# A change to a kernel

A Trainium2 kernel in Tile. Each change is traced through the code before it is run; then its result is given, and at the end why.

## The inputs

From the reference program:

~~~python
D_MODEL = 1024
BATCH = 1
SEQ = 512
DEPTH = 2
GRID_W = 64
CTX_LEN = 256
N_EVEN = (DEPTH + 1) // 2
N_ODD = DEPTH // 2
LAST_EVEN = (DEPTH - 1) - (DEPTH - 1) % 2
EPS = 1e-6
N_MOD = 9
D_FF = 2816
A_HEADS = D_MODEL // 256
A_HEAD_DIM = 64
A_V_DIM = 2 * A_HEAD_DIM
A_WIDTH = A_HEADS * A_V_DIM
Q_BLOCK = 128
ROPE_BASE = 10000.0
ROPE_FREQS = A_HEAD_DIM // 4
B_GROUPS = D_MODEL // 256
B_GROUP_CH = 128
B_WIDTH = B_GROUPS * B_GROUP_CH
B_CHUNK = 128
Q_COLS = A_HEADS * 2 * A_HEAD_DIM
K_COLS = A_HEADS * 2 * A_HEAD_DIM
V_COLS = A_HEADS * A_V_DIM
Z_COLS = 2 * B_WIDTH
IN_COLS = Q_COLS + K_COLS + V_COLS + Z_COLS
MIX_WIDTH = A_WIDTH + B_WIDTH
C_GROUPS = 4
C_GROUP_CH = D_MODEL // C_GROUPS
kernel_name = "hybrid_diffattn_gmlp_fnet_macaron_dit"
_first_inputs = setup_inputs
_narrow_inputs = setup_inputs
~~~

The reference program's inputs, by name, type and shape:

~~~text
x: float32 [1, 512, 1024]
c: float32 [1, 1024]
ctx: float32 [1, 256, 1024]
c_ctx: float32 [1024]
ada_w: float32 [2, 1024, 9216]
ada_b: float32 [2, 9216]
ffn_w_gu: float32 [2, 2, 1024, 5632]
ffn_w_down: float32 [2, 2, 2816, 1024]
mix_w_in: float32 [1, 1024, 2560]
mix_w_out: float32 [1, 1024, 1024]
diff_lambda: float32 [1, 4, 64]
diff_subln_g: float32 [1, 128]
sgu_norm_g: float32 [1, 4, 128]
sgu_norm_b: float32 [1, 4, 128]
sgu_w: float32 [1, 4, 128, 128]
sgu_b: float32 [1, 4, 128]
fourier_w_out: float32 [1, 1024, 1024]
fourier_b_out: float32 [1, 1024]
final_norm_g: float32 [1024]
~~~

## The kernel

This version passes the check below.

~~~python
from contextlib import ExitStack, contextmanager
from functools import partial
import numpy as np
import concourse.bass as bass
import concourse.tile as tile
from concourse import mybir
from concourse._compat import with_exitstack
from concourse.masks import make_identity
F32 = mybir.dt.float32
F32R = mybir.dt.float32r
BF16 = mybir.dt.bfloat16
AF = mybir.ActivationFunctionType
ALU = mybir.AluOpType
AX = mybir.AxisListType
PSUM = bass.MemoryType.PSUM
P = 128
D = 1024
KD = D // P
T = 512
TC = 256
DFF = 2816
NJ = DFF // P
NMOD = 9
EPS = 1e-6
LAM_INIT = 0.2
SLOTS, TEMPS, WEIGHTS, KEPT = 56, 7, 3, 3
TAIL_FIRST, TAIL_SPLIT = 6, 4
NORM_AT, MOD_AT = 2, 3
DOWN_AT = (0, 0, 0, 0, 3, 0)
ADA0 = dict(early=4, late=4, first_down=2, down=1, ctx=1)
ADA1 = dict(begin=2, end=20, a=2.2, b=3)
FILL = (1.3, 0.5)
EXPAND_AT = (0, 1, 2, 5)
OUT_W_AT = (2, 2, 3, 4, 5, 6, 7, 7)
@with_exitstack
def kernel_body(ctx, tc, a):
    nc = tc.nc
    cpool = ctx.enter_context(tc.tile_pool(name="cpool", bufs=1))
    spool = ctx.enter_context(tc.tile_pool(name="spool", bufs=SLOTS))
    wpool = ctx.enter_context(tc.tile_pool(name="wpool", bufs=WEIGHTS))
    pairs = ctx.enter_context(tc.tile_pool(name="pairs", bufs=2, space=PSUM))
    singles = ctx.enter_context(tc.tile_pool(name="singles", bufs=4, space=PSUM))
    tpool_ = ctx.enter_context(tc.tile_pool(name="tpool_", bufs=TEMPS))
    def slot(shape, dtype, name):
        return spool.tile(shape, dtype, tag="s", name=name)
    def temp(shape, dtype, name):
        return tpool_.tile(shape, dtype, tag="t", name=name)
    ident = cpool.tile([P, P], F32, name="ident")
    make_identity(nc, ident)
    ones_d = cpool.tile([P, P], F32, name="ones_d")
    warm = cpool.tile([P, 1], F32, name="warm")
    ones_e = cpool.tile([P, P], F32, name="ones_e")
    nc.vector.memset(ones_d, 1.0 / D)
    nc.vector.memset(ones_e, 1.0 / P)
    eps_t = cpool.tile([P, 1], F32, name="eps_t")
    nc.vector.memset(eps_t, EPS)
    eps_p = cpool.tile([P, P], F32, name="eps_p")
    nc.vector.memset(eps_p, EPS)
    NV = 2 * 72 + 8 + 8 + 1
    vecs = cpool.tile([P, NV], F32, name="vecs")
    ab = [vecs[:, l * 72:(l + 1) * 72] for l in range(2)]
    fb = vecs[:, 144:152]
    fng = vecs[:, 152:160]
    subg = vecs[:, 160:161]
    modx = [cpool.tile([P, 72], F32, name=f"modx{l}") for l in range(2)]
    modc = cpool.tile([P, 40], F32, name="modc")
    lam = cpool.tile([P, 1], F32, name="lam")
    g08 = cpool.tile([P, 1], F32, name="g08")
    mfb = cpool.tile([P, 8], F32, name="mfb")
    uid = [0]
    def nm(s):
        uid[0] += 1
        return f"{s}_{uid[0]}"
    DVE, ACT, SP = mybir.EngineType.DVE, mybir.EngineType.Activation, mybir.EngineType.SP
    def mark(*engines):
        traced = nc.cur_bb.bb.instructions
        return [next(i for i in reversed(traced) if i.engine == e) for e in engines or (DVE, ACT)]
    @contextmanager
    def behind(last):
        with ExitStack() as st:
            for i in last or ():
                st.enter_context(tc.issue_after(i))
            yield
    fill_in = []
    def bank(name):
        if fill_in:
            return fill_in[0]
        return singles.tile([P, 512], F32, tag="ps", name=nm(name))
    def banks(name):
        return pairs.tile([P, 2, 512], F32, tag="pp", name=nm(name))
    def halves(n, name):
        return [t[:, q:q + 256] for t in [bank(name) for _ in range(n // 2)] for q in (0, 256)]
    def ends(q, k, nk):
        return k == 0 and q % 2 == 0, k == nk - 1 and q % 2 == 1
    def split(src, shape, mk, name):
        hi = mk(shape, F32R, nm(name + "h"))
        lo = mk(shape, F32R, nm(name + "l"))
        nc.scalar.copy(hi, src)
        nc.vector.tensor_tensor(lo, src, hi.bitcast(F32), ALU.subtract)
        return hi, lo
    def load_w(src, shape, keep=False, pin=None):
        n = int(np.prod(shape[1:]))
        if keep:
            assert n <= 512
            raw = wpool.tile([P, 512], F32, tag="rk", name=nm("rk"), bufs=KEPT)
            wl = slot([P, 512], F32R, nm("ws"))
            wh = slot([P, 512], F32R, nm("ws"))
        else:
            wl = wpool.tile([P, 1024], F32R, tag="wl", name=nm("wl"))
            wh = wpool.tile([P, 1024], F32R, tag="wh", name=nm("wh"))
            raw = wpool.tile([P, 1024], F32, tag="raw", name=nm("raw"))
        out = []
        for t in (raw, wh, wl):
            t = t[:, :n]
            if len(shape) == 3:
                t = t.rearrange("p (k c) -> p k c", k=shape[1])
            out.append(t)
        raw, wh, wl = out
        nc.sync.dma_start(raw, src)
        nc.scalar.copy(wh, raw)
        with behind(pin):
            nc.vector.tensor_tensor(wl, raw, wh.bitcast(F32), ALU.subtract)
        return wh, wl
    def mm3(ps, w, x, first, last):
        nc.tensor.matmul(ps, w[0], x[0], start=first, stop=False)
        nc.tensor.matmul(ps, w[1], x[0], start=False, stop=False)
        nc.tensor.matmul(ps, w[0], x[1], start=False, stop=last)
    def rsqrt(v, w, eps=EPS, mk=None):
        r0 = (mk or temp)([P, w], F32, nm("r0"))
        va = temp([P, w], F32, nm("va"))
        sq = temp([P, w], F32, nm("rq"))
        nc.scalar.activation(r0, v, AF.Abs_reciprocal_sqrt, bias=eps_t)
        nc.vector.tensor_scalar(va, v, eps, None, ALU.add)
        nc.scalar.activation(sq, r0, AF.Square)
        nc.vector.scalar_tensor_tensor(sq, sq, -0.5, va, ALU.mult, ALU.mult)
        nc.vector.scalar_tensor_tensor(r0, sq, 1.5, r0, ALU.add, ALU.mult)
        return r0
    class Norm:
        def __init__(self, w):
            self.w, self.acc, self.last = w, None, None
        def add(self, x, last=False):
            sq = temp([P, self.w], F32, nm("sq"))
            nc.scalar.activation(sq, x, AF.Square)
            if self.acc is None:
                self.acc = sq
                nc.scalar.activation(warm, sq[:, 0:1], AF.Abs_reciprocal_sqrt, bias=eps_t)
            elif last:
                self.last = sq
            else:
                nc.vector.tensor_tensor(self.acc, self.acc, sq, ALU.add)
        def rstd(self, mk=None):
            ps = bank("nps")[:, :self.w]
            if self.last is not None:
                nc.tensor.matmul(ps, ones_d, self.acc, start=True, stop=False)
                nc.tensor.matmul(ps, ones_d, self.last, start=False, stop=True)
            else:
                nc.tensor.matmul(ps, ones_d, self.acc, start=True, stop=True)
            self.r = rsqrt(ps, self.w, mk=mk)
    def modulated(x, r, scale1, shift, hi, lo, w):
        t = temp([P, w], F32, nm("mt"))
        nc.vector.scalar_tensor_tensor(t, x, scale1, r, ALU.mult, ALU.mult)
        nc.scalar.activation(hi, t, AF.Identity, bias=shift)
        nc.vector.scalar_tensor_tensor(lo, t, shift, hi.bitcast(F32), ALU.add, ALU.subtract)
    class Ada:
        def __init__(self, pool, loaded=True):
            self.pool = pool
            self.cb = pool.tile([P, D], F32, tag="cb", name=nm("cb"), bufs=1)
            if loaded:
                nc.sync.dma_start(self.cb, a["cb"])
                nc.scalar.activation(self.cb, self.cb, AF.Silu)
            self.ccb = None
        def ctx(self):
            self.ccb = self.pool.tile([P, D], F32, tag="ccb", name=nm("ccb"), bufs=1)
            nc.sync.dma_start(self.ccb, a["ccb"])
            nc.scalar.activation(self.ccb, self.ccb, AF.Silu)
        def load(self, l, i):
            w = self.pool.tile([P, D], F32, tag="aw", name=nm("aw"))
            nc.sync.dma_start(w, a["adaT"][l, i])
            return w
        def dot(self, w, out, c):
            junk = self.pool.tile([P, D], BF16, tag="junk", name=nm("junk"), bufs=1)
            nc.vector.scalar_tensor_tensor(junk, w, 1.0, c, ALU.mult, ALU.mult, accum_out=out)
        def one(self, l, i, with_c=False):
            w = self.load(l, i)
            self.dot(w, modx[l][:, i:i + 1], self.cb)
            if with_c:
                self.dot(w, modc[:, i:i + 1], self.ccb)
        def fin(self, dst, l, j, k=None):
            s = slice(8 * j, 8 * j + 8) if k is None else slice(8 * j + k, 8 * j + k + 1)
            one = 1.0 if j in (1, 4, 7) else 0.0
            nc.vector.scalar_tensor_tensor(dst[:, s], dst[:, s], one, ab[l][:, s], ALU.add, ALU.add)
            if j in (2, 8):
                nc.vector.tensor_scalar(dst[:, s], dst[:, s], 0.5, None, ALU.mult)
    def col(m, j, k):
        return m[:, 8 * j + k:8 * j + k + 1]
    xs = [cpool.tile([P, T], F32, name=f"x{k}") for k in range(KD)]
    def hpair(k):
        return (slot([P, T], F32R, nm(f"hh{k}")), slot([P, T], F32R, nm(f"hl{k}")))
    def hview(h, s):
        return (h[0][:, s], h[1][:, s])
    SEG = [slice(0, 256), slice(256, 512)]
    FULL = slice(0, T)
    def residual(ps, xt, gt):
        nc.vector.scalar_tensor_tensor(xt, ps, gt, xt, ALU.mult, ALU.add)
    def down(wsrc, k0, nk, outs, hook=None):
        for m in range(KD):
            w = load_w(wsrc(m, k0, nk), [P, nk, P])
            for xt, yt, gt, wd in outs:
                ps = bank("dps")[:, :wd]
                for i in range(nk):
                    mm3(ps, (w[0][:, i], w[1][:, i]), yt(k0 + i), i == 0, i == nk - 1)
                residual(ps, xt(m), gt(m))
            if hook is not None:
                hook(m)
    def tail_w(wsrc, k0, nk):
        return [load_w(wsrc(m, k0, nk), [P, nk, P], True) for m in range(KD)]
    calls = [0]
    def down_tails(ws, k0, nk, tails, first=None):
        pending = late = None
        norm_at = DOWN_AT[calls[0]]
        calls[0] += 1
        for ti, (xt, yt, gt, wd, (each, rstd, end)) in enumerate(tails):
            if first is not None and first[ti] is not None:
                first[ti](pending[0])
                pending[1](0, TAIL_FIRST)
                late = partial(pending[1], TAIL_FIRST, KD)
                pending = None
                if len(first) > len(tails):
                    first[-1]()
            if pending is not None:
                late = partial(pending[1], TAIL_SPLIT, KD)
            for m0 in (0, 4):
                if m0 and ti == len(tails) - 1:
                    for m in range(4, KD):
                        ps = (bank("dps") if m < 6 else banks("dps")[:, 0])[:, :wd]
                        for i in range(nk):
                            mm3(ps, (ws[m][0][:, i], ws[m][1][:, i]), yt(k0 + i), i == 0, i == nk - 1)
                        residual(ps, xt(m), gt(m))
                        each(m)
                    if late is not None:
                        late()
                    break
                ps = halves(4, "dps")
                for i in range(nk):
                    for q in range(4):
                        w = ws[m0 + q]
                        mm3(ps[q], (w[0][:, i], w[1][:, i]), yt(k0 + i), *ends(q, i, nk))
                    if m0 == 0 and i == norm_at and pending is not None:
                        pending[0]()
                for q in range(4):
                    residual(ps[q], xt(m0 + q), gt(m0 + q))
                for q in range(4):
                    each(m0 + q)
                if m0 == 0 and pending is not None:
                    pending[1](0, TAIL_SPLIT)
            else:
                if late is not None:
                    late()
            pending = (rstd, end)
        return pending
    def kept(src):
        ws = [load_w(src[:, b * 4:b * 4 + 4], [P, 4, P], True) for b in range(2)]
        return lambda k: (ws[k // 4][0][:, k % 4], ws[k // 4][1][:, k % 4])
    def first_w(l, i):
        return [kept(a["wgu"][2 * l + i, j, q]) for j in range(2) for q in range(2)]
    def ffn(l, i, h, gate, tails, chunks, mid=None, ctx=None, extra=None, start=None, w1=None, ahead=None, between=None):
        li = 2 * l + i
        acts, actc = {}, {}
        def evac(g, u, wd, hi, lo):
            s = temp([P, wd], F32, nm("sil"))
            nc.scalar.activation(s, g, AF.Silu)
            p = temp([P, wd], F32, nm("prod"))
            nc.vector.tensor_tensor(p, s, u, ALU.mult)
            nc.scalar.copy(hi, p)
            nc.vector.tensor_tensor(lo, p, hi.bitcast(F32), ALU.subtract)
        def act_tiles(j):
            if j not in acts:
                acts[j] = (slot([P, T], F32R, nm("ah")), slot([P, T], F32R, nm("al")))
            return acts[j]
        def gu_x(j, w, sg, hook=None):
            wd = sg.stop - sg.start
            g = bank("g")[:, :wd]
            u = bank("u")[:, :wd]
            for o, ww in ((g, w[0]), (u, w[1])):
                for k in range(KD):
                    mm3(o, ww(k), hview(h[k], sg), k == 0, k == KD - 1)
                    if hook is not None and o is u and k == NORM_AT:
                        hook()
            hi, lo = act_tiles(j)
            evac(g, u, wd, hi[:, sg], lo[:, sg])
        pins = []
        def at_mid(mid, k):
            if k == MOD_AT:
                mid[0]()
                mid[1]()
                pins.extend(mark())
        def gu_first(nj, sg, weights, before=None, after=None):
            wd = sg.stop - sg.start
            if wd == T:
                o = [bank("gu") for _ in range(4)] + [t[:, b] for t in (banks("gu"), banks("gu")) for b in range(2)]
            else:
                o = halves(2 * nj, "gu")
            for k in range(KD):
                if before is not None:
                    before(k)
                w = weights(k)
                for i, ps in enumerate(o):
                    mm3(ps, w(i), hview(h[k], sg), *(ends(i, k, KD) if wd < T else (k == 0, k == KD - 1)))
                if after is not None:
                    after(k)
            for j in range(nj):
                hi, lo = act_tiles(j)
                evac(o[2 * j], o[2 * j + 1], wd, hi[:, sg], lo[:, sg])
        def gu_c(j, w, hook=None):
            b = bank("gc").rearrange("p (a t) -> p a t", a=2)
            for i, ww in enumerate(w):
                for k in range(KD):
                    mm3(b[:, i], ww(k), hcv(k), k == 0, k == KD - 1)
                    if hook is not None and i == 1 and k == NORM_AT:
                        hook()
            t = slot([P, 2, TC], F32R, nm("ac"))
            actc[j] = t
            evac(b[:, 0], b[:, 1], TC, t[:, 0], t[:, 1])
        def wgu(j):
            out = []
            for q in range(2):
                w = load_w(a["wgu"][li, j, q], [P, KD, P])
                out.append(lambda k, w=w: (w[0][:, k], w[1][:, k]))
            return out
        def wsrc(m, k0, nk):
            return a["wdn"][li, m][:, k0:k0 + nk]
        def hcv(k):
            return ctx["h"][k][:, 0], ctx["h"][k][:, 1]
        def yc(k):
            return actc[k][:, 0], actc[k][:, 1]
        if start is not None:
            gu_first(4, FULL, *start)
            j1 = 4
        else:
            def weights(k):
                return lambda i: w1[i](k)
            gu_first(2, SEG[0], weights, after=lambda k: at_mid(mid, k))
            gu_first(2, SEG[1], weights)
            j1 = 2
        last = len(chunks) - 1
        for ci, (c0, cn) in enumerate(chunks):
            if ci == last:
                with behind(mark(DVE, ACT, SP) if li == 0 else None):
                    ws = tail_w(wsrc, c0, cn)
            for j in range(max(j1, c0), c0 + cn):
                with behind(pins if j < 4 else None):
                    w = wgu(j)
                if j == NJ - 1:
                    if ctx is not None:
                        gu_c(j, w)
                    gu_x(j, w, SEG[0])
                    first = [None] * (len(tails) - 1) + [partial(gu_x, j, w, SEG[1])]
                    if between is not None:
                        first.append(between)
                else:
                    gu_x(j, w, FULL)
                    if ctx is not None and ci > 0:
                        gu_c(j, w)
                    first = None
                if j == NJ - 3:
                    wn = ahead()
                if extra is not None:
                    extra(j)
            if ci < last:
                outs = [(lambda m: xs[m], lambda k: acts[k], gate, T)]
                if ctx is not None and ci > 0:
                    outs.append((cx, yc, ctx["gate"], TC))
                down(wsrc, c0, cn, outs, hook=None if extra is None else lambda m: extra(ci, m))
            if ctx is not None and ci == 1:
                for b0, bn in chunks[:1]:
                    for j in range(b0, b0 + bn):
                        gu_c(j, wgu(j))
                        extra(-1)
                    down(wsrc, b0, bn, [(cx, yc, ctx["gate"], TC)])
        tl = []
        for kind, aft in tails:
            if kind == "ctx":
                tl.append((cx, yc, ctx["gate"], TC, aft))
            else:
                tl.append((lambda m, sg=kind: xs[m][:, sg], lambda k, sg=kind: hview(acts[k], sg), gate,
                           kind.stop - kind.start, aft))
        return down_tails(ws, *chunks[-1], tl, first), wn
    def next_h(l, js, segs):
        h = []
        tails = []
        for sg in segs:
            wd = sg.stop - sg.start
            n = Norm(wd)
            def each(m, n=n, sg=sg):
                n.add(xs[m][:, sg])
            def rstd(n=n):
                n.rstd()
            def end(a=0, b=KD, n=n, sg=sg, wd=wd):
                if not h:
                    h.extend(hpair(k) for k in range(KD))
                for k in range(a, b):
                    hi, lo = hview(h[k], sg)
                    modulated(xs[k][:, sg], n.r, col(modx[l], js + 1, k), col(modx[l], js, k), hi, lo, wd)
            tails.append((sg, (each, rstd, end)))
        return h, tails
    rtok = cpool.tile([P, 4, 2], F32, name="rtok")
    def fourier_h(segs):
        h = []
        tails = []
        for sg in segs:
            n = Norm(256)
            def scaled(a=0, b=KD, sg=sg):
                if not h:
                    h.extend(hpair(k) for k in range(KD))
                for k in range(a, b):
                    hi, lo = hview(h[k], sg)
                    s1 = col(modx[1], 4, k)
                    nc.scalar.activation(hi, xs[k][:, sg], AF.Copy, scale=s1)
                    nc.vector.scalar_tensor_tensor(lo, xs[k][:, sg], s1, hi.bitcast(F32), ALU.mult, ALU.subtract)
            def each(m, n=n, sg=sg, scaled=scaled):
                n.add(xs[m][:, sg])
                if sg.start:
                    scaled(m, m + 1)
            def rstd(n=n, sg=sg):
                ps = bank("nps")[:, :4]
                for i in range(2):
                    nc.tensor.matmul(ps[:, 2 * i:2 * i + 2], n.acc[:, i * P:i * P + P], ones_d[:, 0:2], start=True, stop=True)
                r = rsqrt(ps, 4)
                t0 = sg.start // P
                nc.vector.tensor_copy(rtok[:, t0:t0 + 2], r.rearrange("p (t c) -> p t c", t=2))
            def end(a=0, b=KD, sg=sg, scaled=scaled):
                if not sg.start:
                    scaled(a, b)
            tails.append((sg, (each, rstd, end)))
        return h, tails
    st0 = ExitStack()
    apool = st0.enter_context(tc.tile_pool(name="apool", bufs=2))
    crow = wpool.tile([P, D], F32, tag="raw", name="crow")[0:1]
    nc.sync.dma_start(crow, a["cb"][0:1])
    for k in range(KD):
        nc.sync.dma_start(xs[k], a["xT"][:, k])
    nc.sync.dma_start(vecs, a["vecs"])
    nc.scalar.activation(crow, crow, AF.Silu)
    ada = Ada(apool, False)
    cps = []
    for b in range(2):
        cps.append(bank("cb"))
        nc.tensor.matmul(cps[b], ones_d[0:1], crow[:, b * 512:b * 512 + 512], start=True, stop=True)
    nc.scalar.activation(warm[0:1], crow[:, 0:1], AF.Abs_reciprocal_sqrt, bias=eps_t[0:1])
    ps = bank("nps")
    sqs = []
    for k in range(KD):
        sqs.append(slot([P, T], F32, nm("sq")))
        nc.scalar.activation(sqs[k], xs[k], AF.Square)
        for o, i in ((k - 1, k),) * (k % 2) + ((k - 3, k - 1),) * (k % 4 == 3):
            nc.vector.tensor_tensor(sqs[o], sqs[o], sqs[i], ALU.add)
        if k % 4 == 3:
            nc.tensor.matmul(ps, ones_d, sqs[k - 3], start=k == 3, stop=k == 7)
    for b in range(2):
        nc.scalar.activation(ada.cb[:, b * 512:b * 512 + 512], cps[b], AF.Copy, scale=float(D))
    pins = {"sums": mark()}
    r0 = rsqrt(ps, T)
    pins["norm"] = mark()
    h = [hpair(k) for k in range(KD)]
    def start(k):
        with behind(pins["sums"] if k == 0 else pins["h"] if k == 1 else None):
            for j in (1, 0):
                ada.one(0, 8 * j + k)
                ada.fin(modx[0], 0, j, k)
        modulated(xs[k], r0, col(modx[0], 1, k), col(modx[0], 0, k), h[k][0], h[k][1], T)
        if k == 0:
            pins["h"] = mark()
    def start_w(k):
        with behind(pins["norm"] if k == 0 else pins["h"] if k < 3 else None):
            w = load_w(a["w0"][k], [P, 8, P], pin=pins["h"][:1] if k == 0 else None)
        return lambda i: (w[0][:, i], w[1][:, i])
    cxt = [slot([P, 2, TC], F32, f"cx{k}") for k in range(KD // 2)]
    def cx(m):
        return cxt[m // 2][:, m % 2]
    hc1 = []
    def ctx_h(js, norm, out, ks=range(KD)):
        for k in ks:
            t = slot([P, 2, TC], F32R, nm("hc"))
            out.append(t)
            modulated(cx(k), norm.r, col(modc, js + 1, k), col(modc, js, k), t[:, 0], t[:, 1], TC)
    def modulation(l, j, k, x=True, c=False):
        w = ada.load(l, 8 * j + k)
        for on, dst, src, layer in ((x, modx[l], ada.cb, l), (c, modc, ada.ccb, 0)):
            if on:
                ada.dot(w, dst[:, 8 * j + k:8 * j + k + 1], src)
                ada.fin(dst, layer, j, k)
    nc1 = Norm(TC)
    def ctx_load():
        with behind(mark(SP)):
            for k in range(KD // 2):
                nc.sync.dma_start(cxt[k], a["cxT"][:, 2 * k:2 * k + 2])
            ada.ctx()
    def ctx_add(k):
        for q in range(2):
            nc1.add(cx(2 * k + q))
    def modulations(js, c):
        return [((1 + c) * 1.1, partial(modulation, 0, j, k, c=c)) for j in js for k in range(KD)]
    jobs = [(0, ctx_load)] + modulations([2], True)
    jobs += [(0.7, partial(ctx_add, k)) for k in range(KD // 2)]
    jobs.append((1, nc1.rstd))
    for k in range(KD):
        jobs += [(1.1, partial(modulation, 0, j, k, False, True)) for j in (1, 0)]
        jobs.append((0.8, partial(ctx_h, 0, nc1, hc1, [k])))
    rest = modulations([3, 4], True) + modulations([5, 6, 7, 8], False)
    jobs += rest
    budget = [0]
    def some(us):
        budget[0] += us
        while jobs and budget[0] >= jobs[0][0]:
            c, f = jobs.pop(0)
            budget[0] -= c
            with behind(mark(DVE, ACT, SP) if len(jobs) < len(rest) or not rest else None):
                f()
    def extra0(j, m=None):
        if j == 7 and m is None and len(jobs) > 90:
            while jobs[0][0] > 1.5 or not jobs[0][0]:
                jobs.pop(0)[1]()
        if m is None:
            some(ADA0["ctx"] if j < 0 else ADA0["early"] if j < 8 else ADA0["late"])
        else:
            some(ADA0["first_down"] if j == 0 else ADA0["down"])
        if j == 0 and m == KD - 1:
            while len(jobs) > len(rest):
                jobs.pop(0)[1]()
            budget[0] = 0
    h2, tails = next_h(0, 3, SEG)
    hc2 = []
    nctx = Norm(TC)
    tails.insert(0, ("ctx", (lambda m: nctx.add(cx(m)), lambda: nctx.rstd(slot), lambda a=0, b=KD: None)))
    srcs = [a["wk"][0], a["wq"][0], a["wu"][0], a["wu"][1]]
    ws = []
    def mix_w(n):
        while len(ws) < n:
            ws.append(kept(srcs[len(ws)]))
    mid, _ = ffn(0, 0, h, lambda m: col(modx[0], 2, m), tails, [(0, 8), (8, 5), (13, 5), (18, 4)],
              ctx={"h": hc1, "gate": lambda m: col(modc, 2, m)}, extra=extra0, start=(start_w, start), ahead=lambda: None,
              between=lambda: mix_w(4))
    some(999)
    st0.close()
    stq = ExitStack()
    qpool = stq.enter_context(tc.tile_pool(name="qpool", bufs=4))
    st1 = ExitStack()
    gpool = st1.enter_context(tc.tile_pool(name="gpool", bufs=1))
    lt = gpool.tile([P, 2, 64], F32, name="lt")
    ls = gpool.tile([P, 2], F32, name="ls")
    lamv = gpool.tile([P, 256], F32, name="lamv")
    nc.sync.dma_start(lamv, a["lam"])
    lv = lamv.rearrange("p (a b d) -> p a b d", a=2, b=2)
    nc.vector.tensor_tensor(lt, lv[:, :, 0], lv[:, :, 1], ALU.mult)
    nc.vector.tensor_reduce(ls, lt, AX.X, ALU.add)
    nc.scalar.activation(ls, ls, AF.Exp)
    nc.vector.tensor_tensor(lam, ls[:, 1:2], ls[:, 0:1], ALU.subtract)
    nc.vector.tensor_scalar(lam, lam, -LAM_INIT, None, ALU.add)
    nc.vector.tensor_scalar(g08, subg, 1.0 - LAM_INIT, None, ALU.mult)
    def token_major(wname, outs_x, outs_c, c0, pin=None, pre=(), hook=None):
        for kp in range(KD // 2):
            if kp < len(pre):
                w = pre[kp]
            else:
                with behind(pin):
                    w = load_w(a[wname][:, 2 * kp:2 * kp + 2, c0:c0 + 512], [P, 2, 512])
            for q in range(2):
                k = 2 * kp + q
                st = [(o, (h2[k][0][:, t * P:t * P + P], h2[k][1][:, t * P:t * P + P]))
                      for t, o in enumerate(outs_x)]
                st += [(o, (hc2[k][:, 0, t * P:t * P + P], hc2[k][:, 1, t * P:t * P + P]))
                       for t, o in enumerate(outs_c)]
                for o, s in st:
                    nc.tensor.matmul(o, s[0], w[0][:, q], start=k == 0, stop=False)
                    nc.tensor.matmul(o, s[0], w[1][:, q], start=False, stop=False)
                    nc.tensor.matmul(o, s[1], w[0][:, q], start=False, stop=k == KD - 1)
            if hook is not None:
                hook(kp)
    def rotated(f, later=False):
        sw = temp([P, T], F32, nm("qs"))
        for b in range(0, P, 64):
            nc.sync.dma_start(sw[b:b + 32], f[b + 32:b + 64])
            nc.sync.dma_start(sw[b + 32:b + 64], f[b:b + 32])
        nc.vector.tensor_tensor(f, f, rc, ALU.mult)
        nc.vector.tensor_tensor(sw, sw, rsn, ALU.mult)
        nc.vector.tensor_tensor(f, f, sw, ALU.add)
        if later:
            return f
        return split(f, [P, T], slot, "rot")
    def proj(w, x, width):
        ps = bank("pj")[:, :width]
        for k in range(KD):
            mm3(ps, w(k), x(k), k == 0, k == KD - 1)
        return ps
    def weights(src):
        w = load_w(src, [P, KD, P])
        return lambda k: (w[0][:, k], w[1][:, k])
    def ctx_keys(w):
        ctx_evac(proj(w, lambda k: (hc2[k][:, 0], hc2[k][:, 1]), TC))
    def ctx_evac(ps):
        if len(kc) % 2 == 0:
            kraw.append(slot([P, 2, TC], F32, nm("kraw")))
        nc.scalar.copy(kraw[-1][:, len(kc) % 2], ps)
        kc.append(None)
        if len(kc) % 2 == 0:
            kc[-1] = kc[-2] = split(kraw[-1], [P, 2, TC], slot, "kc") if len(kc) == 2 else kraw[-1]
    def key_evac(f, ps):
        nc.scalar.copy(f, ps)
    def query_evac(f, ps):
        nc.scalar.activation(f, ps, AF.Copy, scale=64 ** -0.5)
    def gelu_evac(f, ps):
        nc.scalar.activation(f, ps, AF.Gelu_apprx_tanh)
    qf, kf, kc, kraw = [], [], [], []
    mix_w(4)
    rc = gpool.tile([P, T], F32, name="rope_c")
    rsn = gpool.tile([P, T], F32, name="rope_s")
    nc.sync.dma_start(rc, a["rope_c"])
    nc.sync.dma_start(rsn, a["rope_s"])
    fs = [slot([P, T], F32, nm("qf")) for _ in ws]
    for si, sg in enumerate(SEG):
        o = halves(4, "pj")
        for k in range(KD):
            for q in range(4):
                mm3(o[q], ws[q](k), hview(h2[k], sg), *ends(q, k, KD))
            if si == 0 and k == 2:
                mid[0]()
                mid[1]()
                pin1 = mark()
        for f, ps, ev in zip(fs, o, (key_evac, query_evac, gelu_evac, gelu_evac)):
            ev(f[:, sg], ps)
    ctx_h(3, nctx, hc2)
    kf.append(rotated(fs[0]))
    qf.append(rotated(fs[1]))
    ut = fs[2:]
    ctx_keys(ws[0])
    ng = gpool.tile([P, 512], F32, name="ng")
    nb = gpool.tile([P, 512], F32, name="nb")
    nc.sync.dma_start(ng, a["sgu_g"])
    nc.sync.dma_start(nb, a["sgu_b"])
    sgub = slot([P, 4, P], F32, "sgub")
    nc.sync.dma_start(sgub, a["sgu_bias"].rearrange("p (g c) -> p g c", g=4))
    pv = [bank("vg") for _ in range(4)]
    token_major("wg", pv, [], 0, pin1)
    stats = gpool.tile([P, 16, 6], F32, name="stats")
    mv = gpool.tile([P, 16, 2], F32, name="mv")
    vgs = []
    for t in range(4):
        v = slot([P, 512], F32, nm("vg"))
        nc.scalar.activation(v, pv[t], AF.Gelu_apprx_tanh)
        vgs.append(v)
        for g in range(4):
            nc.vector.bn_stats(stats[:, 4 * t + g], v[:, g * P:g * P + P])
            nc.vector.bn_aggr(mv[:, 4 * t + g], stats[:, 4 * t + g])
    for g in range(2, 4):
        ps = proj(weights(a["wu"][g]), lambda k: h2[k], T)
        ut.append(slot([P, T], F32, f"ut{g}"))
        gelu_evac(ut[g], ps)
    rs = rsqrt(mv[:, :, 1], 16)
    vg = []
    for t in range(4):
        for g in range(4):
            i = 4 * t + g
            nc.vector.tensor_scalar(vgs[t][:, g * P:g * P + P], vgs[t][:, g * P:g * P + P],
                                    mv[:, i, 0:1], rs[:, i:i + 1], ALU.subtract, ALU.mult)
        nc.vector.tensor_tensor(vgs[t], vgs[t], ng, ALU.mult)
        nc.vector.tensor_tensor(vgs[t], vgs[t], nb, ALU.add)
        vg.append(split(vgs[t], [P, 512], slot, "vg"))
    yb = []
    def mixing():
        wsg = load_w(a["sgu_w"], [P, 4, P])
        for g in range(4):
            ps = bank("mx").rearrange("p (n c) -> p n c", n=4)
            s = slice(g * P, g * P + P)
            for n in range(4):
                nc.tensor.matmul(ps[:, n], vg[n][0][:, s], wsg[0][:, g], start=True, stop=False)
                nc.tensor.matmul(ps[:, n], vg[n][0][:, s], wsg[1][:, g], start=False, stop=False)
                nc.tensor.matmul(ps[:, n], vg[n][1][:, s], wsg[0][:, g], start=False, stop=True)
            y = slot([P, 4, P], F32, nm("yg"))
            nc.vector.tensor_tensor(y, ps, sgub[:, g].unsqueeze(1).to_broadcast([P, 4, P]), ALU.add)
            yv = y.rearrange("p n c -> p (n c)")
            nc.vector.tensor_tensor(yv, yv, ut[g], ALU.mult)
            yb.append(split(yv, [P, T], slot, "yb"))
    for hd in range(1, 4):
        w = weights(a["wk"][hd])
        f = (slot if hd > 1 else temp)([P, T], F32, nm("kf"))
        key_evac(f, proj(w, lambda k: h2[k], T))
        kf.append(rotated(f, hd > 1))
        ctx_keys(w)
        f = (slot if hd > 1 else temp)([P, T], F32, nm("qf"))
        query_evac(f, proj(weights(a["wq"][hd]), lambda k: h2[k], T))
        qf.append(rotated(f, hd > 1))
        if hd == 2:
            mixing()
    wv = [load_w(a["wv"][:, 2 * kp:2 * kp + 2], [P, 2, 512]) for kp in range(2)]
    queues = [nc.gpsimd, nc.sync]
    def rows(dst, b, src, m):
        queues.append(queues.pop(0))
        queues[1].dma_start(dst[64 * b:64 * b + 64].bitcast(F32), src[64 * m:64 * m + 64].bitcast(F32))
    qs, ks = [], []
    def expand(hd):
        q2, k2 = [], []
        if hd > 1:
            kf[hd] = split(kf[hd], [P, T], slot, "rot")
        if hd == 2:
            kc[2] = kc[3] = split(kc[2], [P, 2, TC], slot, "kc")
        if hd > 1:
            qf[hd] = split(qf[hd], [P, T], slot, "rot")
        c = [slot([P, 2, TC], F32R, nm("c2")) for _ in range(2)]
        for i in range(2):
            for m in range(2):
                for b in range(2):
                    rows(c[i][:, m], b, kc[hd][i][:, hd % 2], m)
        for m in range(2):
            k = [slot([P, T], F32R, nm("k2")) for _ in range(2)]
            for i in range(2):
                for b in range(2):
                    rows(k[i], b, kf[hd][i], m)
            k2.append((k, (c[0][:, m], c[1][:, m])))
        for m in range(2):
            q = qpool.tile([P, T], F32R, tag="q", name=nm("q2"))
            for b in range(2):
                rows(q, b, qf[hd][b], m)
            q2.append(q)
        qs.append(q2)
        ks.append(k2)
    def expansions(kp):
        if kp < 2:
            expand(kp)
    v3 = banks("v")
    pvx = [bank("v") for _ in range(4)] + [v3[:, 0], v3[:, 1]]
    token_major("wv", pvx[:4], pvx[4:], 0, pre=wv, hook=expansions)
    vt = [slot([P, 512], F32, nm("v")) for _ in pvx]
    for i, (t, p) in enumerate(zip(vt, pvx)):
        (nc.vector.tensor_copy if i % 2 else nc.scalar.copy)(t, p)
    st1.close()
    st2 = ExitStack()
    tpool = st2.enter_context(tc.tile_pool(name="tpool", bufs=2))
    o = bank("o")
    tps = [bank("tp").rearrange("p (k c) -> p k c", k=4) for _ in range(2)]
    fill_in.append(bank("fill"))
    ya = []
    e2 = []
    wtail = []
    def wo(m):
        return load_w(a["wo"][m][:, 0:4], [P, 4, P])
    def filler():
        w = wo(0)
        for m in range(KD):
            wn = wo(m + 1) if m + 1 < KD else None
            ps = bank("fl")
            for k in range(4):
                mm3(ps, (w[0][:, k], w[1][:, k]), yb[k], k == 0, k == 3)
                yield 0.65
            residual(ps, xs[m], col(modx[0], 5, m))
            for i in range(KD):
                if OUT_W_AT[i] == m:
                    with behind(mark()):
                        wtail.append(load_w(a["wo"][i][:, 4:8], [P, 4, P], True))
            yield -1
            w = wn
    todo = filler()
    debt = [0.0]
    def fill(us):
        debt[0] += us
        while debt[0] > 0:
            t = next(todo, None)
            if t is None or t < 0:
                return t is not None
            debt[0] -= t
    class Step:
        def __init__(self, hd, qt):
            self.hd, self.qt = hd, qt
        def scores(self):
            hd, cols = self.hd, slice(self.qt * P, self.qt * P + P)
            self.mx = [tpool.tile([P, 1], F32, tag=f"mx{m}", name=nm("mx")) for m in range(2)]
            self.sm = tpool.tile([P, 2], F32, tag="sm", name=nm("sm"))
            self.p = []
            sc = []
            for m in range(2):
                t = banks("sc").rearrange("p b n -> p (b n)")[:, :768]
                q = qs[hd][m][:, cols]
                kx, kctx = ks[hd][m]
                for i in range(2):
                    nc.tensor.matmul(t[:, 0:512], q, kx[i], start=i == 0, stop=i == 1)
                    nc.tensor.matmul(t[:, 512:768], q, kctx[i], start=i == 0, stop=i == 1)
                sc.append(t)
            for m in range(2):
                nc.vector.tensor_reduce(self.mx[m], sc[m], AX.X, ALU.max, negate=True)
            for m in range(2):
                p = tpool.tile([P, 768], F32, tag=f"p{m}", name=nm("p"), bufs=2)
                nc.scalar.activation(p, sc[m], AF.Exp, bias=self.mx[m],
                                     accum_out=self.sm[:, m:m + 1])
                self.p.append(p)
            sm = self.sm
            self.c = tpool.tile([P, 2], F32, tag="c", name=nm("c"))
            nc.vector.reciprocal(self.c[:, 0:1], sm[:, 1:2])
            nc.vector.scalar_tensor_tensor(self.c[:, 0:1], self.c[:, 0:1], sm[:, 0:1], lam, ALU.mult, ALU.mult)
            nc.vector.tensor_tensor(self.c[:, 1:2], sm[:, 0:1], sm[:, 0:1], ALU.mult)
            if self.qt == 0:
                e2.append(temp([P, 4, P], F32, nm("e2")))
            self.e2 = e2[-1]
            nc.scalar.activation(self.e2[:, self.qt], eps_p, AF.Copy, scale=self.c[:, 1:2])
        def difference(self):
            p = self.p
            nc.vector.scalar_tensor_tensor(p[0], p[1], self.c[:, 0:1], p[0], ALU.mult, ALU.add)
        def transposed(self, at, b, nk):
            tp = tps[b // 4]
            c = self.qt % 2 * P
            for kk in range(nk):
                nc.tensor.transpose(tp[:, kk], self.p[0][:, (b + kk) * P:(b + kk + 1) * P], ident)
            for i in range(0, nk, 2):
                if b == 0:
                    nc.scalar.copy(at[(b + i) // 2][:, :, c:c + P], tp[:, i:i + 2])
                else:
                    nc.vector.tensor_copy(at[(b + i) // 2][:, :, c:c + P], tp[:, i:i + 2])
    def head_norm(o, hd):
        sq = temp([P, T], F32, nm("osq"))
        nc.scalar.activation(sq, o, AF.Square)
        n = tps[1].rearrange("p k c -> p (k c)")
        nc.tensor.matmul(n, ones_e, sq, start=True, stop=False)
        for qt in range(4):
            nc.tensor.matmul(n[:, qt * P:qt * P + P], e2[hd][:, qt], ident, start=False, stop=qt == 3)
        r = temp([P, T], F32, nm("hr"))
        nc.scalar.activation(r, n, AF.Ln)
        nc.scalar.activation(r, r, AF.Exp, scale=-0.5)
        y = temp([P, T], F32, nm("ya"))
        va = temp([P, T], F32, nm("hv"))
        nc.scalar.activation(va, n, AF.Copy, scale=-0.5)
        nc.scalar.activation(sq, r, AF.Square)
        nc.vector.tensor_tensor(va, va, sq, ALU.mult)
        nc.vector.scalar_tensor_tensor(y, o, g08, r, ALU.mult, ALU.mult)
        nc.vector.scalar_tensor_tensor(y, va, 1.5, y, ALU.add, ALU.mult)
        ya.append(split(y, [P, T], slot, "ya"))
    steps = [Step(hd, qt) for hd in range(4) for qt in range(4)]
    tc.keep_in_program_order(nc.scalar.preload_act_table_set("natural_log_exp_and_others"))
    at = None
    def values(hd, half):
        es = slice(hd * P, hd * P + P)
        oh = o[:, half * 256:half * 256 + 256]
        for kk in range(6):
            nc.tensor.matmul(oh, vt[kk][:, es], at[kk // 2][:, kk % 2], start=kk == 0, stop=kk == 5)
        if half == 1:
            head_norm(o, hd)
    for s in range(len(steps) + 2):
        if s < len(steps):
            steps[s].scores()
            for hd in range(2, 4):
                if s == EXPAND_AT[hd]:
                    expand(hd)
        if 0 < s <= len(steps):
            steps[s - 1].difference()
        if s % 2 == 1 and s > 2:
            values((s - 3) // 4, (s - 3) % 4 // 2)
            fill(FILL[1])
        else:
            fill(FILL[0])
        if 0 < s <= len(steps):
            prev = steps[s - 1]
            if s % 2 == 1:
                at = [slot([P, 2, 256], F32, nm("at")) for _ in range(3)]
            prev.transposed(at, 0, 4)
            prev.transposed(at, 4, 2)
    while fill(1000):
        pass
    fill_in.clear()
    st2.close()
    stq.close()
    st3 = ExitStack()
    apool = st3.enter_context(tc.tile_pool(name="apool1", bufs=2))
    ymix = yb + ya
    h3, tails = next_h(0, 6, SEG)
    def out_src(wname):
        return lambda m, k0, nk: a[wname][m][:, k0:k0 + nk]
    def out_tails(ws, ys, gate, tails):
        tl = [(lambda m, sg=sg: xs[m][:, sg], lambda k, sg=sg: hview(ys[k], sg), gate, sg.stop - sg.start, aft)
              for sg, aft in tails]
        return down_tails(ws, 4, 4, tl)
    w1 = first_w(0, 1)
    mid = out_tails(wtail, ymix, lambda m: col(modx[0], 5, m), tails)
    chunks = [(0, 6), (6, 6), (12, 6), (18, 4)]
    jobs.extend((1.1, partial(modulation, 1, j, k)) for j in range(NMOD) for k in range(KD))
    budget[0] = 0
    h4, tails = next_h(1, 0, SEG)
    rest = []
    def extra1(j, m=None):
        nonlocal ada
        if j == ADA1["begin"] and m is None:
            with behind(mark()):
                ada = Ada(apool)
        elif m is None and ADA1["begin"] < j < ADA1["end"]:
            some(ADA1["a"])
    def extra2(j, m=None):
        if m is None and j < ADA1["end"]:
            some(ADA1["b"])
    mid, w1 = ffn(0, 1, h3, lambda m: col(modx[0], 8, m), tails, chunks, mid=mid, w1=w1,
                  ahead=lambda: first_w(1, 0), extra=extra1)
    def dft_tables():
        return load_w(a["dft_c"], [P, 512], True), [load_w(a["dft_t"][:, t], [P, 512], True) for t in range(4)]
    h5, tails = fourier_h(SEG)
    mid, (tc_, tt) = ffn(1, 0, h4, lambda m: col(modx[1], 2, m), tails, chunks, mid=mid, w1=w1, ahead=dft_tables, extra=extra2)
    some(999)
    st3.close()
    st4 = ExitStack()
    fpool = st4.enter_context(tc.tile_pool(name="fpool", bufs=1))
    dc = fpool.tile([P, KD], F32, name="dc")
    ds = fpool.tile([P, 4], F32, name="ds")
    dcs = fpool.tile([P, 4, 2], F32, name="dcs")
    dch, dcl = (fpool.tile([P, KD], F32R, name=n) for n in ("dch", "dcl"))
    dsh, dsl = (fpool.tile([P, 4], F32R, name=n) for n in ("dsh", "dsl"))
    alt = fpool.tile([P, 2], F32R, name="alt")
    def constant():
        nc.vector.memset(alt.bitcast(F32), 0.0)
        nc.vector.memset(dcs, 0.0)
        nc.vector.tensor_scalar(dc, modx[1][:, 24:32], float(T) ** 0.5, None, ALU.mult)
        nc.vector.tensor_tensor(ds, dc[:, 0::2], dc[:, 1::2], ALU.add)
        for src, hi, lo in ((dc, dch, dcl), (ds, dsh, dsl)):
            nc.vector.tensor_copy(hi, src)
            nc.vector.tensor_tensor(lo, src, hi.bitcast(F32), ALU.subtract)
        nc.vector.tensor_copy(alt[:, 0:1], tc_[0][:, 128:129].bitcast(F32))
        ps = bank("dc")[:, :4]
        for kt in range(2):
            cs = slice(256 * kt, 256 * kt + P)
            mm3(ps, (tc_[0][:, cs], tc_[1][:, cs]), (dch[:, kt::2], dcl[:, kt::2]), kt == 0, kt == 1)
        nc.vector.tensor_copy(dcs[:, :, 0], ps)
    gh = [[None] * 4 for _ in range(4)]
    ny = fpool.tile([P, 4, 2, 4], F32R, name="ny")
    for t0, g in [(t0, g) for t0 in (0, 2) for g in range(4)]:
        if 2 * t0 + g in (4, 5):
            ps = banks("G")[:, :, :256]
        else:
            ps = bank("G").rearrange("p (t c) -> p t c", t=2)
        for t in range(2):
            ts_ = slice((t0 + t) * P, (t0 + t) * P + P)
            for kt in range(2):
                hk = h5[2 * g + kt]
                cs = slice(256 * kt, 256 * kt + 256)
                nc.tensor.matmul(ps[:, t], hk[0][:, ts_], tc_[0][:, cs], start=kt == 0, stop=False)
                nc.tensor.matmul(ps[:, t], hk[0][:, ts_], tc_[1][:, cs], start=False, stop=False)
                nc.tensor.matmul(ps[:, t], hk[1][:, ts_], tc_[0][:, cs], start=False, stop=kt == 1)
        pair = [slot([P, 2, 256], F32R, nm("gt")) for _ in range(2)]
        for t in range(2):
            rt = rtok[:, t0 + t, 0:1]
            nc.scalar.activation(pair[0][:, t], ps[:, t], AF.Copy, scale=rt)
            nc.vector.scalar_tensor_tensor(pair[1][:, t], ps[:, t], rt, pair[0][:, t].bitcast(F32),
                                           ALU.mult, ALU.subtract)
            gh[t0 + t][g] = (pair[0][:, t], pair[1][:, t])
        for q in range(2):
            nc.vector.tensor_copy(ny[:, t0:t0 + 2, q, g], pair[q][:, :, 128].bitcast(F32))
        if t0 == 0 and g == 0:
            constant()
            mid[0]()
            mid[1]()
    COS, SIN = slice(0, 258), slice(256, 512)
    pn = bank("pn")[0:4, :258]
    for t in range(4):
        mm3(pn, (ny[:, t, 0], ny[:, t, 1]), (tt[t][0][:, COS], tt[t][1][:, COS]), t == 0, t == 3)
        if t == 0:
            for d in (dsh, dsl):
                nc.tensor.matmul(pn[:, 0:2], d, alt, start=False, stop=False)
    fn = fpool.tile([4, 512], F32, name="fn")
    nc.vector.tensor_copy(fn[:, 0:257], pn[:, 0:257])
    nc.vector.tensor_copy(fn[:, 511:256:-1], pn[:, 1:256])
    fnh = fpool.tile([4, 512], F32R, name="fnh")
    fnl = fpool.tile([4, 512], F32R, name="fnl")
    nc.scalar.copy(fnh, fn)
    nc.vector.tensor_tensor(fnl, fn, fnh.bitcast(F32), ALU.subtract)
    for k in range(KD):
        nc.vector.tensor_tensor(mfb[:, k:k + 1], col(modx[1], 5, k), fb[:, k:k + 1], ALU.mult)
    yf = []
    for g in range(4):
        e = bank("E")
        od = bank("O")
        for dst, c0, cols in ((e[:, :258], 0, COS), (od[:, :256], 128, SIN)):
            for t in range(4):
                mm3(dst, (gh[t][g][0][:, c0:c0 + P], gh[t][g][1][:, c0:c0 + P]),
                    (tt[t][0][:, cols], tt[t][1][:, cols]), t == 0, t == 3)
        ob = temp([P, 256], F32, nm("ob"))
        nc.scalar.copy(ob, od[:, :256])
        nc.vector.memset(ob[0:1], 0.0)
        for tl, (f, r) in enumerate(((ALU.subtract, ALU.add), (ALU.add, ALU.subtract))):
            y = slot([P, T], F32, nm("yf"))
            nc.vector.tensor_tensor(y[:, 0:257:256], e[:, 0:257:256], dcs[:, g], ALU.add)
            nc.vector.tensor_tensor(y[:, 1:256], e[:, 1:256], ob[:, 1:256], f)
            nc.vector.tensor_tensor(y[:, 511:256:-1], e[:, 1:256], ob[:, 1:256], r)
            hi, lo = split(y, [P, T], slot, "yf")
            if tl == 1:
                nc.sync.dma_start(hi[0:1].bitcast(F32), fnh[g:g + 1].bitcast(F32))
                nc.sync.dma_start(lo[0:1].bitcast(F32), fnl[g:g + 1].bitcast(F32))
            yf.append((hi, lo))
    ws = tail_w(out_src("wf"), 4, 4)
    h6, tails = next_h(1, 6, SEG)
    down(lambda m, k0, nk: a["wf"][m][:, k0:k0 + nk], 0, 4,
         [(lambda m: xs[m], lambda k: yf[k], lambda m: col(modx[1], 5, m), T)],
         hook=lambda m: nc.scalar.activation(xs[m], xs[m], AF.Identity, bias=mfb[:, m:m + 1]))
    w1 = first_w(1, 1)
    mid = out_tails(ws, yf, lambda m: col(modx[1], 5, m), tails)
    tails = []
    for sg in SEG:
        n = Norm(256)
        def each(m, n=n, sg=sg):
            n.add(xs[m][:, sg], m == KD - 1 and sg.stop == T)
        def end(a0=0, b0=KD, n=n, sg=sg):
            ot = []
            for k in range(a0, b0, 2):
                t = slot([P, 2, 256], F32, nm("out"))
                for q in range(2):
                    nc.scalar.activation(t[:, q], xs[k + q][:, sg], AF.Copy, scale=fng[:, k + q:k + q + 1])
                ot.append(t)
            for i, t in enumerate(ot):
                for q in range(2):
                    nc.vector.tensor_tensor(t[:, q], t[:, q], n.r, ALU.mult)
                k = a0 + 2 * i
                if i == 0 and a0 == 0 and sg.stop == T:
                    for q in range(2):
                        nc.sync.dma_start(a["out"][:, k + q, sg], t[:, q])
                else:
                    nc.sync.dma_start(a["out"][:, k:k + 2, sg], t)
        tails.append((sg, (each, n.rstd, end)))
    last = ffn(1, 1, h6, lambda m: col(modx[1], 8, m), tails, chunks, mid=mid, w1=w1, ahead=lambda: None)[0]
    last[0]()
    last[1]()
    st4.close()
def _tables():
    t = np.arange(T)
    inv = (np.float32(10000.0) ** (-np.arange(16, dtype=np.float32) / np.float32(16))).astype(np.float32)
    ang = np.stack([(t // 64)[:, None] * inv, (t % 64)[:, None] * inv], axis=1).astype(np.float32)
    c, s = np.cos(ang), np.sin(ang)
    rc = np.zeros((2, 2, 2, 16, T), np.float32)
    rs = np.zeros((2, 2, 2, 16, T), np.float32)
    for ax in range(2):
        for hf in range(2):
            rc[:, hf, ax] = c[:, ax].T
            rs[:, hf, ax] = s[:, ax].T * (-1 if hf == 0 else 1)
    ch = np.arange(256)
    dc = np.zeros((256, 256))
    dc[:, 0:128] = np.cos(2 * np.pi * (np.outer(ch, np.arange(128)) % 256) / 256)
    dc[:, 128] = np.cos(np.pi * (ch % 2))
    dc[:, 129:256] = np.sin(2 * np.pi * (np.outer(ch, np.arange(1, 128)) % 256) / 256)
    dc /= 16.0
    ph = 2 * np.pi * (np.outer(t, np.arange(257)) % T) / T
    dt = np.concatenate([np.cos(ph), np.sin(ph[:, 1:256])], axis=1) / np.sqrt(float(T))
    return {
        "rope_c": rc.reshape(P, T), "rope_s": rs.reshape(P, T),
        "dft_c": np.ascontiguousarray(dc.astype(np.float32).reshape(2, P, 256).transpose(1, 0, 2).reshape(P, 512)),
        "dft_t": np.ascontiguousarray(dt.astype(np.float32).reshape(4, P, T).transpose(1, 0, 2)),
    }
def _layout(x, c, ctx, c_ctx, ada_w, ada_b, ffn_w_gu, ffn_w_down, mix_w_in, mix_w_out, diff_lambda,
            diff_subln_g, sgu_norm_g, sgu_norm_b, sgu_w, sgu_b, fourier_w_out, fourier_b_out, final_norm_g):
    ct = np.ascontiguousarray
    def rows(w):
        return w.reshape(-1, P, w.shape[-1]).transpose(1, 0, 2)
    def tiles(w):
        k, m = w.shape
        return w.reshape(k // P, P, m // P, P).transpose(2, 1, 0, 3)
    def wide(v):
        return np.broadcast_to(v.reshape(1, -1), (P, v.size))
    o = {}
    o["xT"] = rows(x[0].T)
    o["cxT"] = rows(ctx[0].T)
    o["cb"] = wide(c[0])
    o["ccb"] = wide(c_ctx)
    o["adaT"] = ada_w.transpose(0, 2, 1).reshape(2, 72, P, D)
    o["vecs"] = np.concatenate(
        [ada_b[0].reshape(72, P).T, ada_b[1].reshape(72, P).T, fourier_b_out[0].reshape(8, P).T,
         final_norm_g.reshape(8, P).T, diff_subln_g[0].reshape(1, P).T], axis=1)
    o["lam"] = wide(diff_lambda[0])
    gu = ffn_w_gu.reshape(4, KD, P, 2, NJ, P)
    o["wgu"] = gu.transpose(0, 4, 3, 2, 1, 5)
    o["w0"] = gu[0][:, :, :, :4].transpose(0, 1, 3, 2, 4).reshape(KD, P, 8, P)
    dn = ffn_w_down.reshape(4, NJ, P, KD, P)
    o["wdn"] = dn.transpose(0, 3, 2, 1, 4)
    w = mix_w_in[0]
    def halves(w):
        return w.reshape(D, 8, 2, 2, 16).transpose(0, 1, 3, 2, 4).reshape(D, 512)
    o["wq"] = tiles(halves(w[:, 0:512]))
    o["wk"] = tiles(halves(w[:, 512:1024]))
    o["wv"] = rows(w[:, 1024:1536])
    o["wu"] = tiles(w[:, 1536:2048])
    o["wg"] = rows(w[:, 2048:2560])
    mo = mix_w_out[0]
    o["wo"] = tiles(np.concatenate([mo[512:], mo[:512]], axis=0))
    perm = []
    for g in range(4):
        perm += [256 * g + i for i in range(128)]
        perm += [256 * g + 128] + [256 * g + 256 - i for i in range(1, 128)]
    o["wf"] = tiles(fourier_w_out[0][perm])
    o["sgu_w"] = sgu_w[0].transpose(2, 0, 1)
    o["sgu_g"] = wide(sgu_norm_g[0])
    o["sgu_b"] = wide(sgu_norm_b[0])
    o["sgu_bias"] = wide(sgu_b[0])
    return {k: ct(v) for k, v in o.items()}
def kernel(**inputs):
    import concourse.bacc as _bacc
    import concourse.tile as _tile
    from concourse.bass_utils import run_bass_kernel_spmd as _run
    nc = _bacc.Bacc("TRN2", target_bir_lowering=False, num_devices=1)
    arrays = _layout(**{k: np.asarray(v) for k, v in inputs.items()})
    arrays.update(_tables())
    aps = {}
    for name, v in arrays.items():
        aps[name] = nc.dram_tensor(f"in_{name}", v.shape, mybir.dt.from_np(v.dtype), kind="ExternalInput").ap()
    aps["out"] = nc.dram_tensor("out_dram", (P, KD, T), F32, kind="ExternalOutput").ap()
    with _tile.TileContext(nc) as tc:
        kernel_body(tc, aps)
    r = _run(nc, [{f"in_{k}": v for k, v in arrays.items()}], core_ids=[0])
    got = r.results[0]["out_dram"]
    return np.ascontiguousarray(got.transpose(2, 1, 0).reshape(1, T, D))
~~~

## The check

Each version is built for the chip and then run in the instruction-level simulator with its race detector on. The run must end, and the outputs must be finite and agree with the reference within bounds. A version can fail by a data race, a semaphore race, a deadlock, NaN or inf, wrong values, a read of memory that it has not written, or a refusal by the build. The simulator fills memory that was never written with NaN and refuses most reads of bytes that still belong to an earlier tile. Tile gives a tile its slot at its first write; tiles of one tag take their slots in the order in which the code first writes them, while other ready work may be reordered; a deadlock over slots is found when the kernel is built. The race detector takes semaphore waits and drains, with what follows from them, as order. Queue order serves between TensorE's matmuls and transposes, except in the row-tile case below; on another engine it does not order a compute instruction's write after an earlier compute instruction's read, whatever the distance. It also counts as data races, when nothing orders them, two engines on one PSUM bank and 32-partition quadrant, reads included; two matmuls from different row tiles of one tiling mode into one bank and quadrant; and two Pool instructions in which different Q7 cores both read or both write the same 16 partitions, the cores being counted from each operand's start partition. A wait on an engine's compute instruction covers its earlier compute instructions. Most reads of SBUF or PSUM bytes last written under another tensor's name are refused, padding included.

## Change 1, to the kernel above

~~~diff
--- before.py
+++ after.py
@@ -23,7 +23,7 @@
 NMOD = 9
 EPS = 1e-6
 LAM_INIT = 0.2
-SLOTS, TEMPS, WEIGHTS, KEPT = 56, 7, 3, 3
+SLOTS, TEMPS, WEIGHTS, KEPT = 55, 7, 3, 3
 TAIL_FIRST, TAIL_SPLIT = 6, 4
 NORM_AT, MOD_AT = 2, 3
 DOWN_AT = (0, 0, 0, 0, 3, 0)
~~~

### Trace

1. The diff has one hunk. `SLOTS` goes from 56 to 55, with `TEMPS`, `WEIGHTS` and `KEPT` unchanged. It touches only `spool`, tag "s", where every tile made by `slot(...)` takes one slot. No shape, index, PSUM bank or semaphore is written differently, and SBUF use shrinks by 2 KiB per partition, so space closes. The remaining question is slot liveness.

2. First FFN, last chunk `(18, 4)`: `tail_w` takes 8 x 2 = 16, `h` 16, `hc1` 8, `cxt` 4, and acts/actc for j=18..20 take 6+3, for 53. At j=21 `gu_c(j, w)` comes first and makes 54. Its matmuls are the last readers of `hc1`, so 8 slots return before `acts[21]` is needed. This closes under 55.

3. Its tails: `first[2]` runs `gu_x(21, SEG[1])`, which finishes `h`. Live then are weights 16, acts 8, `cxt` 4, the `nctx` result 1 and six `h2` pairs 12, for 41. `mix_w(4)` adds 4 x 4 = 16, reaching 57, above even 56. Is that a hang? The last slots wait for tail weights; the SEG1 `m0 = 0` matmuls read `ws[0..3]` with operands already written, and need no mix weight. They return 8 slots, so the wait ends.

4. Mixing, before `mixing()`: `h2` 16, `hc2` 8, kf/qf 0 and 1 8, `kc` 2, `kraw` 1, kf2/qf2 2, `ut` 4, `sgub` 1, `vg` 8, for 50. Each g adds y and two yb, then frees y and one `ut`: peaks 53, 54, 55. At g=3 y makes 54, and its PSUM input means every `vg` reader is done, so 8 return. The peak of 55 fits exactly.

5. Expansions: 47 live after hd=3; `expand(0)` reaches 53, falls to 49; `expand(1)` writes `c`, releasing `kc`, and stays at 53. Afterwards 49 remain and `vt` adds 6, for 55 even with no `h2` freed. In attention the start is 31; expansions reach about 43, and the later `wtail` 16, `ya` 8 and `at` 3 come as `ks` falls away. This closes.

6. Output projection: `ya` 8, `wtail` 16, `w1` 16, for 40; the `yb` half of `ymix` was last read by the filler. `pending[1](0, TAIL_SPLIT)` needs 8 for `h3`, after the matmuls that last read `wtail[0..3]`. This closes.

7. `ffn(0, 1, ...)`, last chunk `(18, 4)`, with `ahead=lambda: first_w(1, 0)`. In code order: `h3` holds 16; `ws = tail_w(...)` takes 16, total 32; acts 18 and 19 take 4, total 36; at j=19 `wn = ahead()` makes 2 x 2 calls of `kept`, each two `load_w(..., True)` with `wl` and `wh`, 16 more, total 52; acts 20 makes 54. At j=21, `gu_x(j, w, SEG[0])` first writes hi (55) and lo (56) of `acts[21]`. The 56th has no free slot now.

8. Can one of the 55 be released first? `ws` is read only in `down_tails`, where each of the two SEG tails needs it. Acts 18..20 are read by both tails. `wn` is read only by the next FFN, from `h4`, which comes from these tails. `h3` is read last by `partial(gu_x, j, w, SEG[1])`, placed after the SEG0 tail.

9. Could those SEG1 matmuls be reordered ahead and free `h3`? Their `g` and `u` are "ps" tiles, tag of `bufs=4`. First writes keep code order, so both SEG0 groups come first: `ps = halves(4, "dps")` for `m0` 0 and 4 takes 2 + 2 banks, all four. Each group needs `yt(21)` at i=3, whose mm3 third matmul reads `x[1]`, the lo of `acts[21]`. Until then no `residual` frees a bank. `fill_in` was cleared, and `pairs` serves only `banks(...)`. So `g` for SEG1 has no bank, `h3` is not finished, and lo has no slot.

10. The cycle is: lo of `acts[21]` waits for a slot; slots wait for `h3` or the tails; the tails wait for lo; SEG1 `gu_x` waits for the tails' banks. No schedule within the first-write order escapes it. `ffn(1, 0)` would be similar in size: 16+16+8 plus `dft_tables` 10 is 50, which closes.

11. Ranking: the slot cycle in the second FFN is certain, and slot deadlocks are found at the build, before any value is computed. The earlier phases fit or drain. Forecast: the build stops on a deadlock over the "s" slots.

Verdict before the run: it deadlocks (chance of passing: 4 in 100).

### Result

The version deadlocked.

~~~text
DeadlockException: Deadlock detected!
Tile raw_2044_11443 (needed by I-11444, InstDMACopy from kernel.py::119) is waiting for a slot of tag 'raw' of pool 'wpool' (bufs=3); all of that tag's slots are held by raw_2025_11357, raw_2028_11363, raw_2041_11437.
Tile al_1934_10702 (needed by I-10708, InstTensorTensor from kernel.py::275) is waiting for a slot of tag 's' of pool 'spool' (bufs=55); all of that tag's slots are held by ah_1865_10423, ah_1881_10503, ah_1921_10631, ah_1933_10701, al_1866_10424, al_1882_10504, al_1922_10632, hh0_1424_8026, hh1_1426_8028, hh2_1428_8030, hh3_1430_8032, hh4_1432_8034, hh5_1434_8036, hh6_1436_8038, hh7_1438_8040, hl0_1425_8027, hl1_1427_8029, hl2_1429_8031, hl3_1431_8033, hl4_1433_8035, hl5_1435_8037, hl6_1437_8039, hl7_1439_8041, ws_1834_10314, ws_1835_10315, ws_1837_10320, ws_1838_10321, ws_1840_10326, ws_1841 [cut]
Tile rk_2396_13315 (needed by I-13318, InstDMACopy from kernel.py::119) is waiting for a slot of tag 'rk' of pool 'wpool' (bufs=3); all of that tag's slots are held by rk_2387_13297, rk_2390_13303, rk_2393_13309.
Tile g_1949_10841 (needed by I-10843, InstMatmult from kernel.py::125) is waiting for a slot of tag 'ps' of pool 'singles' (bufs=4); all of that tag's slots are held by dps_1937_10709, dps_1938_10710, dps_1943_10775, dps_1944_10776.
If the tiles on a line above must be live at the same time, raise bufs= for their tag or give some of them another tag.
  line 1103, in kernel: with _tile.TileContext(nc) as tc:
~~~

## Trying a fix

Steps 7 to 10 found it. `al_1934` is the lo half of `acts[21]`, the 56th live tile of tag 's' with `bufs=55`; `hh0_1424` to `hl7_1439` are the held `h3`, and `g_1949`, the SEG1 gate, waits behind four `dps` banks. A repair must let `acts[21]` be written before the last of the sixteen `w1` tiles.

~~~diff
--- before.py
+++ after.py
@@ -363,5 +363,5 @@
                         gu_c(j, w)
                     first = None
-                if j == NJ - 3:
+                if j == NJ - 1:
                     wn = ahead()
                 if extra is not None:
~~~

With `h3` 16, tail weights 16 and all acts 8, 40 slots are held before `ahead()`. Its sixteenth tile is still a 56th, but now only that weight waits; the SEG0 tail and SEG1 `gu_x` need no new slot and free `h3`. Then 40 plus six `h4` pairs make 52, and four weights return before the last pairs. `dft_tables` peaks at 50. The risk is a later phase never reached before, though the Fourier and last FFN counts appear to drain. Chance of passing: 90 in 100.

The patched version passed the check.

The run confirms that 55 slots suffice throughout the build and that the results pass in the simulator; the patched version was not run on a chip. It does not measure any peak. The patch cures the fault and keeps `SLOTS` at 55. It gives up the head start of `ahead()`, for `dft_tables` too. "A repair must" is too strong: a repair could also leave the order alone and give one of the 56 tiles another tag, as the message suggests, which would spend the 2 KiB per partition that the change saved.

## Why change 1 failed

The deciding rule is the check's: tiles of one tag are first written in the order in which the code writes them. A prefetched weight written before the last activation therefore keeps its slot, although only the next FFN reads it. The "raw" and "rk" waits are likely consequences behind the cycle. Before the change, the same order of lines was protected by exactly one slot, the 56th.

On a chip. The build stops while the instructions are being ordered, so no program exists and nothing reaches a chip.

The trace in hindsight. Steps 7 to 9 decided the case, and they hold. Step 4 counts one slot too many: each `ut[g]` is last read by the multiply whose result both `yb` tiles are split from, so its slot can return before they are written, and the need there peaks at 54, not 55. The printed holder list is cut, so the 16 tail weights and 16 next weights rest on the code's count. The patched version passed with 55 slots, which bears out that the phases closed in steps 2 to 6, fit or drain, but no run shows each peak separately. For `ffn(1, 0)` in step 10 it shows this only with `dft_tables` moved; with the earlier order the claim rests on the count of 50.

To carry over. When the slot count of a tag shared by activations, kept weights and prefetched weights is lowered, count the live tiles at the last write before a tail, and check whether any holder can finish without that write, PSUM bank waits included. A prefetch written after that last write can wait for its slot without blocking the tail, provided that the work which frees the slot needs no later first write of the same tag and nothing from the prefetch, the slots it holds included, and that neither that work nor the tail is ordered behind the prefetch, as by `issue_after`.
